# Rescheduling the GLA head's superchunk and sample-state loop across the tensor, vector and scalar engines

A Trainium2 kernel in raw Bass, reviewed for correctness before it was run.

## The reference

~~~python
import jax, jax.numpy as jnp
from jax import lax
import numpy as np
D_MODEL = 1024
BATCH = 1
SEQ = 1024
DEPTH = 2
DEC_BATCH = 8
DEC_SEQ = 8
PAST_LEN = 8192
PAGE_SIZE = 128
N_MIXERS = 2
N_POOL_LAYERS = (DEPTH + 1) // 2
N_GLA_LAYERS = DEPTH // 2
EXPAND = 2
D_INNER = EXPAND * D_MODEL
POOL_WINDOWS = (2, 4, 8, 16)
N_POOL_GROUPS = len(POOL_WINDOWS)
POOL_GROUP = D_INNER // N_POOL_GROUPS
POOL_BUF = max(POOL_WINDOWS) - 1
GLA_HEADS = 4
GLA_DK = D_MODEL // 2
GLA_DV = D_INNER
GLA_HK = GLA_DK // GLA_HEADS
GLA_HV = GLA_DV // GLA_HEADS
GLA_RANK = 16
GLA_GATE_NORM = 16.0
GLA_CHUNK = 32
GLA_IN = 2 * GLA_DK + 2 * GLA_DV + GLA_RANK
EPS = 1e-6
F32 = jnp.float32
kernel_name = 'hybrid_pool_gla_adaln_step'
def rmsnorm(x, g):
    xf = x.astype(F32)
    y = xf * lax.rsqrt(jnp.mean(xf * xf, axis=-1, keepdims=True) + EPS)
    return (y * g.astype(F32)).astype(x.dtype)
def pool_mix(u, buf, pos0, w_grp, scale):
    b, L, _ = u.shape
    ext = jnp.concatenate([buf.astype(F32), u.astype(F32)], axis=1)
    cs = jnp.concatenate([jnp.zeros((b, 1, D_INNER), F32), jnp.cumsum(ext, axis=1)], axis=1)
    cs = cs.reshape(b, POOL_BUF + L + 1, N_POOL_GROUPS, POOL_GROUP)
    pos = pos0 + jnp.arange(L)
    hi = POOL_BUF + 1
    means = []
    for gi, w in enumerate(POOL_WINDOWS):
        s = cs[:, hi:hi + L, gi] - cs[:, hi - w:hi - w + L, gi]
        cnt = jnp.minimum(pos + 1, w).astype(F32)
        means.append(s / cnt[None, :, None])
    mean = jnp.stack(means, axis=2)
    diff = mean - ext[:, POOL_BUF:].reshape(b, L, N_POOL_GROUPS, POOL_GROUP)
    mixed = jnp.einsum('blgc,gcd->blgd', diff, w_grp.astype(F32)).reshape(b, L, D_INNER)
    return mixed * scale.astype(F32), ext[:, -POOL_BUF:]
def pool_branch(h, buf, pos0, w_in, w_grp, scale, w_out):
    uz = h @ w_in
    u, z = jnp.split(uz, 2, axis=-1)
    mixed, new_buf = pool_mix(u, buf, pos0, w_grp, scale)
    y = (mixed * jax.nn.silu(z.astype(F32))).astype(h.dtype) @ w_out
    return y, new_buf.astype(buf.dtype)
def gla_recurrence(q, k, v, lg, s0):
    b, L, H, _ = q.shape
    C = GLA_CHUNK
    n = -(-L // C)
    pad = n * C - L
    def chunks(a):
        a = jnp.pad(a.astype(F32), ((0, 0), (0, pad), (0, 0), (0, 0)))
        return a.reshape(b, n, C, H, a.shape[-1]).transpose(1, 0, 3, 2, 4)
    q, k, v, lg = chunks(q), chunks(k), chunks(v), chunks(lg)
    bcum = jnp.cumsum(lg, axis=3)
    blast = bcum[:, :, :, -1:]
    q_dec = q * jnp.exp(bcum)
    k_intra = k * jnp.exp(-bcum)
    k_state = k * jnp.exp(blast - bcum)
    causal = jnp.tril(jnp.ones((C, C), bool))
    att = jnp.where(causal, jnp.einsum('nbhid,nbhjd->nbhij', q_dec, k_intra), 0.0)
    o_intra = jnp.einsum('nbhij,nbhje->nbhie', att, v)
    def step(s, inp):
        qc, kc, vc, dc = inp
        o_inter = jnp.einsum('bhid,bhde->bhie', qc, s)
        s = dc[..., None] * s + jnp.einsum('bhjd,bhje->bhde', kc, vc)
        return s, o_inter
    s_fin, o_inter = lax.scan(step, s0.astype(F32), (q_dec, k_state, v, jnp.exp(blast[:, :, :, 0])))
    o = (o_intra + o_inter).transpose(1, 0, 3, 2, 4).reshape(b, n * C, H, -1)[:, :L]
    return o, s_fin
def gla_branch(h, s0, w_in, w_gate_up, b_gate, norm_g, w_out):
    b, L, _ = h.shape
    proj = h @ w_in
    q, k, v, z, gl = jnp.split(proj, [GLA_DK, 2 * GLA_DK, 2 * GLA_DK + GLA_DV, 2 * GLA_DK + 2 * GLA_DV], axis=-1)
    lg = jax.nn.log_sigmoid((gl @ w_gate_up + b_gate).astype(F32)) / GLA_GATE_NORM
    q = q.astype(F32).reshape(b, L, GLA_HEADS, GLA_HK) * (GLA_HK ** -0.5)
    k = k.reshape(b, L, GLA_HEADS, GLA_HK)
    v = v.reshape(b, L, GLA_HEADS, GLA_HV)
    lg = lg.reshape(b, L, GLA_HEADS, GLA_HK)
    o, s_new = gla_recurrence(q, k, v, lg, s0)
    o = o * lax.rsqrt(jnp.mean(o * o, axis=-1, keepdims=True) + EPS)
    o = o.reshape(b, L, GLA_DV) * norm_g.astype(F32)
    y = (o * jax.nn.silu(z.astype(F32))).astype(h.dtype) @ w_out
    return y, s_new.astype(s0.dtype)
def run_trunk(x, c, pool_bufs, gla_states, pos0, ada_w, ada_b, norm_g, pool_w_in, pool_w_grp, pool_scale,
              pool_w_out, gla_w_in, gla_w_gate_up, gla_b_gate, gla_norm_g, gla_w_out, final_g):
    new_pool, new_gla = [], []
    cs = jax.nn.silu(c)
    for li in range(DEPTH):
        mod = cs @ ada_w[li] + ada_b[li]
        shift, scale, gate = jnp.split(mod, 3, axis=-1)
        h = rmsnorm(x, norm_g[li]) * (1.0 + scale[:, None]) + shift[:, None]
        j = li // N_MIXERS
        if li % N_MIXERS == 0:
            y, st = pool_branch(h, pool_bufs[j], pos0, pool_w_in[j], pool_w_grp[j], pool_scale[j], pool_w_out[j])
            new_pool.append(st)
        else:
            y, st = gla_branch(h, gla_states[j], gla_w_in[j], gla_w_gate_up[j], gla_b_gate[j], gla_norm_g[j], gla_w_out[j])
            new_gla.append(st)
        x = x + gate[:, None] * y
    return rmsnorm(x, final_g), jnp.stack(new_pool), jnp.stack(new_gla)
def setup_inputs(seed: int = 0) -> dict:
    key = jax.random.key(seed)
    ks = jax.random.split(key, 20)
    nrm = lambda k, s, sc: jax.random.normal(k, s, F32) * sc
    return {
        'x_prompt': nrm(ks[0], (BATCH, SEQ, D_MODEL), 1.0),
        'x_sample': nrm(ks[1], (DEC_BATCH, DEC_SEQ, D_MODEL), 1.0),
        'c_prompt': nrm(ks[2], (BATCH, D_MODEL), 1.0),
        'c_sample': nrm(ks[3], (DEC_BATCH, D_MODEL), 1.0),
        'state_pool': nrm(ks[4], (N_POOL_LAYERS, DEC_BATCH, POOL_BUF, D_INNER), 1.0),
        'state_gla': nrm(ks[5], (N_GLA_LAYERS, DEC_BATCH, GLA_HEADS, GLA_HK, GLA_HV), 1.0),
        'ada_w': nrm(ks[6], (DEPTH, D_MODEL, 3 * D_MODEL), 0.5 * D_MODEL ** -0.5),
        'ada_b': nrm(ks[7], (DEPTH, 3 * D_MODEL), 0.02),
        'norm_g': 1.0 + nrm(ks[8], (DEPTH, D_MODEL), 0.02),
        'pool_w_in': nrm(ks[9], (N_POOL_LAYERS, D_MODEL, 2 * D_INNER), D_MODEL ** -0.5),
        'pool_w_grp': nrm(ks[10], (N_POOL_LAYERS, N_POOL_GROUPS, POOL_GROUP, POOL_GROUP), POOL_GROUP ** -0.5),
        'pool_scale': 1.0 + nrm(ks[11], (N_POOL_LAYERS, D_INNER), 0.02),
        'pool_w_out': nrm(ks[12], (N_POOL_LAYERS, D_INNER, D_MODEL), D_INNER ** -0.5),
        'gla_w_in': nrm(ks[13], (N_GLA_LAYERS, D_MODEL, GLA_IN), D_MODEL ** -0.5),
        'gla_w_gate_up': nrm(ks[14], (N_GLA_LAYERS, GLA_RANK, GLA_DK), GLA_RANK ** -0.5),
        'gla_b_gate': nrm(ks[15], (N_GLA_LAYERS, GLA_DK), 0.1),
        'gla_norm_g': 1.0 + nrm(ks[16], (N_GLA_LAYERS, GLA_DV), 0.02),
        'gla_w_out': nrm(ks[17], (N_GLA_LAYERS, GLA_DV, D_MODEL), GLA_DV ** -0.5),
        'final_g': 1.0 + nrm(ks[18], (D_MODEL,), 0.02),
    }
def reference(x_prompt, x_sample, c_prompt, c_sample, state_pool, state_gla, ada_w, ada_b, norm_g,
              pool_w_in, pool_w_grp, pool_scale, pool_w_out, gla_w_in, gla_w_gate_up, gla_b_gate,
              gla_norm_g, gla_w_out, final_g):
    weights = (ada_w, ada_b, norm_g, pool_w_in, pool_w_grp, pool_scale, pool_w_out,
               gla_w_in, gla_w_gate_up, gla_b_gate, gla_norm_g, gla_w_out, final_g)
    pool0 = jnp.zeros((N_POOL_LAYERS, BATCH, POOL_BUF, D_INNER), x_prompt.dtype)
    gla0 = jnp.zeros((N_GLA_LAYERS, BATCH, GLA_HEADS, GLA_HK, GLA_HV), x_prompt.dtype)
    y_prompt, pool_prompt, gla_prompt = run_trunk(x_prompt, c_prompt, pool0, gla0, 0, *weights)
    y_sample, pool_sample, gla_sample = run_trunk(x_sample, c_sample, state_pool, state_gla, PAST_LEN, *weights)
    return (y_prompt, y_sample, pool_prompt, gla_prompt, pool_sample, gla_sample)
_drawn_inputs = setup_inputs
def setup_inputs(seed=0):
    import zlib
    import numpy as np
    out = dict(_drawn_inputs(seed))
    spreads = {}
    factors = {'pool_scale': 8.0, 'gla_norm_g': 8.0, 'final_g': 2.896}
    for name, (base, spread) in spreads.items():
        noise = np.random.default_rng([zlib.crc32(name.encode()), seed]).standard_normal(out[name].shape)
        drawn = base * np.exp(spread * noise) if base else spread * noise
        out[name] = __import__('jax').numpy.asarray(drawn.astype(out[name].dtype))
    for name, factor in factors.items():
        out[name] = (out[name] * factor).astype(out[name].dtype)
    return out
~~~

## The kernel before

This version passed the check below.

Parts that the change does not touch are left out, as marked.

~~~python
import concourse.bass as bass
from concourse import mybir
from contextlib import ExitStack
P = 128
D = 1024
DI = 2048
KD = D // P
NG = 4
GW = DI // NG
KG = GW // P
TP = 1024
NB = 8
TS = 8
NS = NB * TS
T = TP + NS
BUF = 15
SEG = BUF + TS
WE = BUF + TP + NB * SEG
SE0 = BUF + TP
RANK = 16
CH = 32
SUP = 4 * CH
NSUP = TP // SUP
EPS = 1e-6
NC_ = 1 + NB
CG = 32
NT = [(0, 364), (364, 362), (726, 362)]
N2P = TP - NT[2][0]
V_ADAB, V_NG, V_PS, V_BG, V_GN, V_FG = 0, 48, 64, 80, 84, 100
NVEC = 108
POOL_PLAN = [("U0", 1, "0"), ("U1", 1, "1"), ("U2", 1, "0"), ("U3", 1, "1"), ("Z0", 1, "0"),
             ("G01", 1, "10"), ("G23", 1, "10"), ("Z1", 1, "1"), ("Z2", 1, "0"), ("Z3", 1, "1"),
             ("O01", 1, "01"), ("O23", 1, "01"), ("O45", 1, "01"), ("O67", 1, "01")]
GLA_PLAN = [("Q", 1, "0"), ("K", 1, "1"), ("LG", 0, "0"), ("V0", 1, "1"), ("V1", 1, "0"), ("VT0", 0, "1"),
            ("V2", 1, "0"), ("VT1", 0, "1"), ("V3", 1, "0"), ("VT2", 0, "1"), ("VT3", 0, "1"),
            ("Z0", 1, "0"), ("Z1", 1, "0"), ("Z2", 1, "0"), ("ATT", 0, "1"), ("Z3", 1, "0"), ("NRM", 0, "1"),
            ("O01", 1, "01"), ("O23", 1, "01"), ("O45", 1, "01"), ("O67", 1, "01")]
FILL_START, FILL_STEP = 7, 2
MINIS = 11
class Plan:
    def __init__(self, rows):
        self.unit, self.slot, self.names, self.after = {}, {}, [], []
        self.set, self.place, self.in_set = [], [], [0, 0]
        for name, slots, sets in rows:
            self.unit[name] = len(self.set)
            for c in sets:
                self.set.append(int(c))
                self.place.append(self.in_set[int(c)])
                self.in_set[int(c)] += 1
            if slots:
                self.slot[name] = len(self.names)
                self.names.append(name)
                self.after.append(len(self.set))
        self.units, self.slots = len(self.set), len(self.names)
def trunk(nc, x_prompt, x_sample, c_prompt, c_sample, state_pool, state_gla, ada_w, ada_b, norm_g,
          pool_w_in, pool_w_grp, pool_scale, pool_w_out, gla_w_in, gla_w_gate_up, gla_b_gate,
          gla_norm_g, gla_w_out, final_g, y_prompt, y_sample, new_pool_prompt, new_gla_prompt,
          new_pool_sample, new_gla_sample):
    f32, f32r, i8 = mybir.dt.float32, mybir.dt.float32r, mybir.dt.int8
    ACT, ALU = mybir.ActivationFunctionType, mybir.AluOpType
    ds = bass.ds
    PP, GP = Plan(POOL_PLAN), Plan(GLA_PLAN)
    ctx = ExitStack()
    with ctx:
        def sb(name, shape, dt=f32, stack=ctx):
            return stack.enter_context(nc.sbuf_tensor(name, shape, dt))
        ident = sb("ident", [P, P])
        ones = sb("ones", [P, P])
        causal = sb("causal", [P, P], i8)
        causal_s = sb("causal_s", [P, NS], i8)
        seq_rows = sb("seq_rows", [P, NB])
        att_hi = sb("att_hi", [P, NS], f32r)
        vecT = sb("vecT", [P, NVEC])
        mod1 = sb("mod1", [P, 24, NC_])
        cnt_inv = sb("cnt_inv", [P, NG, 16])
        eps = sb("eps", [P, 1])
        gs_tmp = sb("gs_tmp", [P, NS])
        x_cols = sb("x_cols", [P, NSUP + 2])
        xT = sb("xT", [P, KD, T])
        oT = sb("oT", [P, KG, T])
        stage = sb("stage", [P, 2, 1024])
        w_hi = sb("w_hi", [P, 2, 1024], f32r)
        w_lo = sb("w_lo", [P, 2, 1024], f32r)
        G = sb("G", [P, WE + 1])
        PQ = sb("PQ", [P, 2560])
        SZ = sb("SZ", [P, T])
# ... lines 87 to 103 left out
        S = sb("S", [P, GW])
# ... lines 105 to 131 left out
        L = sb("L", [P, T], stack=heads)
# ... lines 133 to 173 left out
        psA = ctx.enter_context(nc.psum_tensor("psA", [P, 3, 512], f32))
        psB = ctx.enter_context(nc.psum_tensor("psB", [P, 3, 512], f32))
        ps = [psA, psB]
        psX = ctx.enter_context(nc.psum_tensor("psX", [P, 2, 512], f32))
        X = [psX[:, i, :] for i in range(2)]
        gl_out = [X[0], X[1], psA[:, 2, :]]
        ps_y = [psA[:, 0:2, :], psB[:, 0:2, :], psX[:, :, :]]
        def sem(name):
            return ctx.enter_context(nc.semaphore(name))
# ... lines 183 to 222 left out
        att_done, att_ready, o_done, o_evac = sem("att_done"), sem("att_ready"), sem("o_done"), sem("o_evac")
        kT_done, ksT_ready, upd_done, S_ready = sem("kT_done"), sem("ksT_ready"), sem("upd_done"), sem("S_ready")
        smp_arg, smp_exp, smp_ready = sem("smp_arg"), sem("smp_exp"), sem("smp_ready")
        smp_att, smp_attr, smp_kT, ksm_ready = sem("smp_att"), sem("smp_attr"), sem("smp_kT"), sem("ksm_ready")
        s0_loaded = [sem(f"s0_loaded{i}") for i in range(4)]
        s0_stored = [sem(f"s0_stored{i}") for i in range(4)]
        s0_ready, smp_upd = sem("s0_ready"), sem("smp_upd")
        S_stored = sem("S_stored")
        smp_rows_done, smp_rows_out = sem("smp_rows_done"), sem("smp_rows_out")
# ... lines 232 to 509 left out
        def _(sp):
# ... lines 511 to 573 left out
            with sp.Fori(0, NG) as g:
# ... lines 575 to 578 left out
                def store_state(b):
                    wait_apart(sp, s0_ready, g * NB + b + 1)
                    wait_apart(sp, s0_stored[b % 4], g * 32 + (b // 4) * 16 + 16)
                    sp.dma_start(new_gla_sample[0, b, ds(g, 1), :, :].rearrange("a p n -> p (a n)"), v[:, b, :])\
# ... lines 583 to 607 left out
                for s in range(NSUP + 2):
# ... lines 609 to 614 left out
                    if s == NSUP:
                        wait_apart(sp, S_ready, (g + 1) * NSUP)
                        sp.dma_start(new_gla_prompt[0, 0, ds(g, 1), :, :].rearrange("a p n -> p (a n)"), S[:])\
                            .then_inc(S_stored, 16)
# ... lines 619 to 635 left out
        def _(pool):
# ... lines 637 to 642 left out
            link(pool.memset(ident[:], 0.0))
            link(pool.affine_select(out=ident[:], in_=ident[:], compare_op=ALU.not_equal, fill=1.0, base=0,
                                    pattern=[[-1, P]], channel_multiplier=1))
            link(pool.memset(csT[:], 0.0))
            link(pool.memset(eps[:], EPS))
            pool.memset(ones[:], 1.0).then_inc(ident_ready, 1)
            link(pool.memset(causal[:], 1))
            link(pool.affine_select(out=causal[:], in_=causal[:], compare_op=ALU.is_ge, fill=0, base=0,
                                    pattern=[[1, P]], channel_multiplier=-1))
            link(pool.memset(seq_two[:], 1.0))
            link(pool.affine_select(out=seq_two[:], in_=seq_two[:], compare_op=ALU.is_ge, fill=0.0, base=0,
                                    pattern=[[-NS, 2], [-TS, NB]], channel_multiplier=1))
            link(pool.affine_select(out=seq_two[:], in_=seq_two[:], compare_op=ALU.is_ge, fill=0.0, base=TS - 1,
                                    pattern=[[NS, 2], [TS, NB]], channel_multiplier=-1))
            link(pool.tensor_tensor(seq_rows[:], seq_two[:, 0, :], seq_two[:, 1, :], ALU.add))
            causal_two = mod1[:].rearrange("p m c -> p (m c)")[:, 0:2 * NS].rearrange("p (h c) -> p h c", h=2)
            for h in range(2):
                cs3 = causal_two[:, h, :].rearrange("p (b t) -> p b t", b=NB)
                link(pool.memset(cs3, 1.0))
                link(pool.affine_select(out=cs3, in_=cs3, compare_op=ALU.is_ge, fill=0.0, base=-NS * h,
                                        pattern=[[-TS, NB], [0, TS]], channel_multiplier=1))
                link(pool.affine_select(out=cs3, in_=cs3, compare_op=ALU.is_ge, fill=0.0, base=NS * h,
                                        pattern=[[TS, NB], [1, TS]], channel_multiplier=-1))
            link(pool.tensor_tensor(causal_two[:, 0, :], causal_two[:, 0, :], causal_two[:, 1, :], ALU.add))
# ... lines 667 to 677 left out
            for j in range(4):
                link(pool.affine_select(out=sel[:], in_=sel[:], compare_op=ALU.not_equal, fill=1.0, base=-CG * j,
                                        pattern=[[-1, NC_]], channel_multiplier=1))
            pool.memset(gs_tmp[:], 0.0).then_inc(consts_ready, 1)
# ... lines 682 to 737 left out
        def _(act):
# ... lines 739 to 845 left out
            def head(g, first):
# ... lines 847 to 897 left out
                    last.then_inc(kp_exp, 1)
                    act.wait_ge(qd_arg, g * NSUP + s + 1)
                    nc.scalar.activation(qd[:], qd[:], ACT.Exp).then_inc(qd_exp, 1)
                    if s >= 1:
                        act.wait_ge(kT_done, g * NSUP + s)
                    nc.scalar.activation(ks[:], L[:, c0:c0 + SUP], ACT.Exp, scale=-1.0,
                                         bias=L[:, c0 + SUP - 1:c0 + SUP]).then_inc(ks_exp, 1)
                def exp_qs(s):
                    if s >= 1:
                        act.wait_ge(o_done, g * NSUP + s)
                    nc.scalar.activation(qs[:], L[:, s * SUP:(s + 1) * SUP], ACT.Exp).then_inc(qs_exp, 1)
                def ksT_out(s):
                    act.wait_ge(kT_done, g * NSUP + s + 1)
                    if s >= 2:
                        act.wait_ge(upd_done, g * NSUP + s - 1)
                    nc.scalar.activation(ksT[:, s % 2, :], ps[1][:, 1, 0:P], ACT.Copy).then_inc(ksT_ready, 1)
                def o_out(s):
                    if s < NSUP:
                        act.wait_ge(o_done, g * NSUP + s + 1)
                        src, c = ps[1][:, 0, :], slice(s * SUP, (s + 1) * SUP)
                    else:
                        act.wait_ge(smp_o_done, g + 1)
                        src, c = X[0][:, 256:512], slice(TP, T)
                    if s >= 2:
                        act.wait_ge(oms_done, g * (NSUP + 1) + s - 1)
                    nc.scalar.activation(sqo[s % 2][:, 0:src.shape[1]], src, ACT.Square).then_inc(osq_ready, 1)
                    nc.scalar.activation(oT[:, :, c], src.rearrange("p (e t) -> p e t", e=KG), ACT.Copy)\
                        .then_inc(o_evac if s < NSUP else smp_o_evac, 1)
                def gate_in(i):
                    u = GP.unit[f"Z{i}"]
                    act.wait_ge(L1.unit_done, units(GP, g, u + 1))
                    if i == 3:
                        act.wait_ge(gated, g * KG + 1)
                    for t, (n0, w) in enumerate(NT):
                        last = nc.scalar.activation(szT[i][:, n0:n0 + w], ps[GP.set[u]][:, t, 0:w], ACT.Silu)
                    last.then_inc(L1.evac[GP.set[u]], 1)
                def high(i):
                    act.wait_ge(gated, g * KG + i + 1)
                    nc.scalar.activation(a_hi[:, i, :], oT[:, i, :], ACT.Copy).then_inc(gated_hi, 1)
                exps(0)
                exp_qs(0)
                act.wait_ge(smp_kT, g + 1)
                nc.scalar.activation(ksT_s[:], ps[1][:, 1, 0:P], ACT.Copy).then_inc(smp_ksT, 1)
                ksT_out(0)
                exps(1)
                for s in range(NSUP):
                    if s in (0, 4):
                        gate_in(s // 4)
                    if s + 1 < NSUP:
                        ksT_out(s + 1)
                    if s + 2 < NSUP:
                        exps(s + 2)
                    o_out(s)
                    if s + 1 < NSUP:
                        exp_qs(s + 1)
                    if s in (1, 5):
                        split_slot(L1, GP, act, g, GP.slot["Z2"] + s // 4)
                gate_in(2)
                act.wait_ge(smp_rows_done, g + 1)
                nc.scalar.activation(smp_rows, X[1], ACT.Copy).then_inc(smp_rows_out, 1)
                split_slot(L1, GP, act, g, GP.slot["O01"])
                o_out(NSUP)
                act.wait_ge(oms_done, (g + 1) * (NSUP + 1))
                nc.scalar.activation(rms_cols[:, 0:NSUP], X[0][:, P:P + NSUP], ACT.Sqrt, bias=eps[:, 0:1],
                                     scale=1.0 / GW)
                nc.scalar.activation(rms_cols[0:NS, NSUP:NSUP + 1], X[0][0:NS, P + NSUP:P + NSUP + 1], ACT.Sqrt,
                                     bias=eps[0:NS, 0:1], scale=1.0 / GW).then_inc(orms_ready, 1)
                high(0)
                high(1)
                high(2)
                gate_in(3)
                split_slot(L1, GP, act, g, GP.slot["O23"])
                high(3)
                u = GP.unit["NRM"]
                act.wait_ge(L1.unit_done, units(GP, g, u + 1))
                for t, (n0, w) in enumerate(NT):
                    last = nc.scalar.activation(rms_row[:, n0:n0 + w], ps[GP.set[u]][:, t, 0:w], ACT.Copy)
                last.then_inc(L1.evac[GP.set[u]], 1)
                for j in range(GP.slot["O45"], GP.slots):
                    split_slot(L1, GP, act, g, j)
                act.sem_clear(chain_a)
            head(0, True)
            with act.Fori(1, NG) as g:
                head(g, False)
            for s in range(NSUP + 1):
                n = P if s < NSUP else NS
                act.wait_ge(yT_done, s + 1)
                if s:
                    act.wait_ge(y_sums, s)
                nc.scalar.activation(squares[0:n, :], ps_y[s % 3][0:n].rearrange("p a n -> p (a n)"), ACT.Square,
                                     accum_out=y_sum[0:n, s:s + 1]).then_inc(y_sums, 1)
                act.wait_ge(y_sums, s + 1)
                nc.scalar.activation(y_rms[0:n, s:s + 1], y_sum[0:n, s:s + 1], ACT.Sqrt, bias=eps[0:n, 0:1],
                                     scale=1.0 / D).then_inc(y_root, 1)
        @block.vector
        def _(dve):
            chain = [0]
            def link(ins):
                chain[0] += 1
                ins.then_inc(chain_v, 1)
                dve.wait_ge(chain_v, chain[0])
            def chain_restart():
                dve.wait_ge(chain_v, chain[0])
                dve.sem_clear(chain_v)
                chain[0] = 0
            for i, s in enumerate(x_order):
                n = P if s < NSUP else NS
# ... lines 1005 to 1105 left out
            with dve.Fori(0, NG) as g:
# ... lines 1107 to 1152 left out
                def state(s):
                    if s == 0:
                        dve.wait_ge(S_stored, g * 16 + 16)
                        dve.wait_ge(upd_done, g * NSUP + s + 1)
                        nc.vector.tensor_copy(S[:], ps[1][:, 2, :]).then_inc(S_ready, 1)
                    else:
                        dve.wait_ge(upd_done, g * NSUP + s + 1)
                        dve.wait_ge(S_ready, g * NSUP + s)
                        nc.vector.scalar_tensor_tensor(out=S[:], in0=S[:], scalar=dec[:, s:s + 1], in1=ps[1][:, 2, :],
                                                       op0=ALU.mult, op1=ALU.add).then_inc(S_ready, 1)
                def ks_rows(b):
                    if b >= 1:
                        dve.wait_ge(smp_upd, g * NB + b)
                    link(nc.vector.tensor_scalar(ksm[:, 0, :], ksT_s[:], seq_rows[:, b:b + 1], None, ALU.mult))
                    nc.vector.scalar_tensor_tensor(out=ksm[:, 1, :], in0=ksT_s[:], scalar=seq_rows[:, b:b + 1],
                                                   in1=ksm[:, 0, :].bitcast(f32), op0=ALU.mult,
                                                   op1=ALU.subtract).then_inc(ksm_ready, 1)
                def sample_state(b):
                    dve.wait_ge(smp_upd, g * NB + b + 1)
                    nc.vector.scalar_tensor_tensor(
                        out=v[:, b, :], in0=v[:, b, :], scalar=dec[:, NSUP + b:NSUP + b + 1], in1=ps[1][:, 2, :],
                        op0=ALU.mult, op1=ALU.add).then_inc(s0_ready, 1)
                def gate_product(i):
                    u = GP.unit[f"Z{i}"]
                    dve.wait_ge(L1.evac[0], evacs(GP, g, u))
                    nc.vector.scalar_tensor_tensor(out=oT[:, i, :], in0=oT[:, i, :],
                                                   scalar=vecT[:, ds(g * KG + (V_GN + i), 1)], in1=szT[i],
                                                   op0=ALU.mult, op1=ALU.mult).then_inc(gated, 1)
                def low(i):
                    for b in range(4):
                        if i == 0:
                            dve.wait_ge(s0_stored[b], g * 32 + 32)
                    if i >= 1:
                        for b in {1: (4,), 2: (5, 6), 3: (7,)}[i]:
                            dve.wait_ge(s0_stored[b % 4], g * 32 + 48)
                    dve.wait_ge(gated_hi, g * KG + i + 1)
                    nc.vector.tensor_tensor(a_lo[:, i, :], oT[:, i, :], a_hi[:, i, :].bitcast(f32),
                                            ALU.subtract).then_inc(L1.act_ready, 1)
                for i in range(3):
                    v_rows(i)
                dve.wait_ge(lg_ready, g + 2)
                l_end = L[:, TP + TS - 1:T:TS].unsqueeze(2).broadcast_to([P, NB, TS])
                nc.vector.tensor_tensor(ks_s[:].rearrange("p (b t) -> p b t", b=NB), l_end,
                                        L[:, TP:T].rearrange("p (b t) -> p b t", b=NB), ALU.subtract).then_inc(smp_arg, 1)
                qd_args(0)
                v_rows(3)
                dve.wait_ge(smp_exp, g + 1)
                nc.vector.tensor_tensor(qd_s, qd_s, qT[:, TP:T].rearrange("p (b t) -> p b t", b=NB), ALU.mult)
                nc.vector.tensor_tensor(ki_s[:], ki_s[:], kT[:, TP:T], ALU.mult)
                nc.vector.tensor_tensor(ks_s[:], ks_s[:], kT[:, TP:T], ALU.mult).then_inc(smp_ready, 1)
                dve.wait_ge(dec_ready, g + 1)
                scale_qk(0)
                scale_qs(0)
                wait_apart(dve, smp_att, g + 1)
                link(nc.vector.copy_predicated(att_s[:], causal_s[:], X[0][:, 0:NS]))
                link(nc.vector.tensor_copy(att_hi[:], att_s[:]))
                nc.vector.tensor_tensor(att_lo[:], att_s[:], att_hi[:].bitcast(f32),
                                        ALU.subtract).then_inc(smp_attr, 1)
                att_out(0)
                dve.wait_ge(smp_ksT, g + 1)
                qd_args(1)
                scale_qk(1)
                for s in range(NSUP + 2):
                    if s >= 2:
                        ks_rows(s - 2)
                    if s + 1 < NSUP:
                        att_out(s + 1)
                    if s + 2 < NSUP:
                        qd_args(s + 2)
                        scale_qk(s + 2)
                    if s < NSUP:
                        state(s)
                    if s + 1 < NSUP:
                        scale_qs(s + 1)
                    if s >= 2:
                        sample_state(s - 2)
                dve.wait_ge(s0_ready, (g + 1) * NB)
                dve.wait_ge(o_evac, (g + 1) * NSUP)
                dve.sem_inc(L1.evac[1], 1)
                dve.wait_ge(smp_o_evac, g + 1)
                gate_product(0)
                gate_product(1)
                dve.wait_ge(orms_ready, g + 1)
                nc.vector.reciprocal(rms_cols[:, 0:NSUP], rms_cols[:, 0:NSUP])
                link(nc.vector.reciprocal(rms_cols[0:NS, NSUP:NSUP + 1], rms_cols[0:NS, NSUP:NSUP + 1]))
                nc.vector.tensor_tensor(rms_diag[:, 0:TP].rearrange("p (s t) -> p s t", s=NSUP),
                                        ident[:].unsqueeze(1).broadcast_to([P, NSUP, P]),
                                        rms_cols[:, 0:NSUP].unsqueeze(2).broadcast_to([P, NSUP, P]), ALU.mult)
                nc.vector.tensor_scalar(rms_diag[0:NS, TP:T], ident[0:NS, 0:NS], rms_cols[0:NS, NSUP:NSUP + 1], None,
                                        ALU.mult).then_inc(odiag_ready, 1)
                low(0)
                gate_product(2)
                low(1)
                low(2)
                gate_product(3)
                low(3)
                u = GP.unit["NRM"]
                dve.wait_ge(L1.evac[GP.set[u]], evacs(GP, g, u))
                for name in ("O01", "O23", "O45", "O67"):
                    add_head(dve, g, name, chain)
                link(nc.vector.memset(G[NS:P, TP:T], 0.0))
                chain_restart()
            nc.vector.memset(gs_tmp[:], 0.0).then_inc(x_final, 1)
            dve.wait_ge(g_rows_loaded, 16)
            for s in range(NSUP + 1):
                n = P if s < NSUP else NS
                dve.wait_ge(y_root, s + 1)
                nc.vector.reciprocal(y_rms[0:n, s:s + 1], y_rms[0:n, s:s + 1]).then_inc(y_inverse, 1)
                dve.wait_ge(y_inverse, s + 1)
                nc.vector.scalar_tensor_tensor(out=y_rows[0:n, s, :], in0=ps_y[s % 3][0:n].rearrange("p a n -> p (a n)"),
                                               scalar=y_rms[0:n, s:s + 1], in1=g_rows[0:n, :], op0=ALU.mult,
                                               op1=ALU.mult).then_inc(y_evac, 1)
        @block.tensor
        def _(pe):
            pe.wait_ge(ident_ready, 1)
            pe.wait_ge(c_loaded, 32)
            for k in range(KD):
                last = nc.tensor.transpose(X[0][:, k * NC_:(k + 1) * NC_], c_rows[:, k * P:(k + 1) * P],
                                           ident[0:NC_, 0:NC_])
            last.then_inc(cT_done, 1)
            for i, s in enumerate(x_order):
                n = P if s < NSUP else NS
# ... lines 1275 to 1421 left out
            def head(g, first):
# ... lines 1423 to 1443 left out
                filled = [0]
                def fill(n):
                    for f in range(filled[0], filled[0] + n):
                        name, k = f"Z{f // KD}", f % KD
                        u = GP.unit[name]
                        if k == 0:
                            set_ready(pe, L1, GP, g, u)
                            slot_ready(pe, L1, GP, g, name)
                        last = product_step(GP.slot[name] % 2, GP.set[u], k, KD, w8, h_hi, h_lo)
                        if k == KD - 1:
                            last.then_inc(L1.unit_done, 1)
                    filled[0] += n
                def scores(s):
                    pe.wait_ge(kp_ready, g * NSUP + s + 1)
                    pe.wait_ge(qd_ready, g * NSUP + s + 1)
                    if s >= 1:
                        pe.wait_ge(att_ready, g * NSUP + s)
                    else:
                        pe.wait_ge(smp_attr, g + 1)
                    for b in range(4):
                        last = nc.tensor.matmul(X[0][:, b * CH:(b + 1) * CH], Kp[:, b, :], qd[:, b * CH:(b + 1) * CH],
                                                start=True, stop=True)
                    last.then_inc(att_done, 1)
                def key_rows(s):
                    pe.wait_ge(ks_ready, g * NSUP + s + 1)
                    if s >= 1:
                        pe.wait_ge(ksT_ready, g * NSUP + s)
                    else:
                        pe.wait_ge(smp_ksT, g + 1)
                    nc.tensor.transpose(ps[1][:, 1, 0:P], ks[:], ident[:]).then_inc(kT_done, 1)
                def output(s):
                    pe.wait_ge(att_ready, g * NSUP + s + 1)
                    if s >= 1:
                        pe.wait_ge(o_evac, g * NSUP + s)
                    for e in range(KG):
                        last = nc.tensor.matmul(ps[1][:, 0, e * P:(e + 1) * P], v[:, s, e * P:(e + 1) * P],
                                                att[:, s % 2, :], start=(e == 0), stop=(s == 0 and e == KG - 1),
                                                skip_group_check=True)
                    if s:
                        pe.wait_ge(S_ready, g * NSUP + s)
                    pe.wait_ge(qs_ready, g * NSUP + s + 1)
                    if s:
                        for e in range(KG):
                            last = nc.tensor.matmul(ps[1][:, 0, e * P:(e + 1) * P], S[:, e * P:(e + 1) * P],
                                                    qs[:], start=False, stop=(e == KG - 1), skip_group_check=True)
                    last.then_inc(o_done, 1)
                def update(s):
                    pe.wait_ge(ksT_ready, g * NSUP + s + 1)
                    if s >= 3:
                        pe.wait_ge(s0_ready, g * NB + s - 2)
                    nc.tensor.matmul(ps[1][:, 2, :], ksT[:, s % 2, :], v[:, s, :], start=True,
                                     stop=True).then_inc(upd_done, 1)
                def sample_scores():
                    set_ready(pe, L1, GP, g, GP.unit["ATT"])
                    pe.wait_ge(smp_ready, g + 1)
                    for half in (slice(0, NS), slice(NS, P)):
                        last = nc.tensor.matmul(X[0][half, 0:NS], ki_s[:], qd_s, start=True, stop=True)
                    last.then_inc(smp_att, 1)
                    for half in (slice(0, NS), slice(NS, P)):
                        last = nc.tensor.matmul(ps[1][half, 1, 0:P], ks_s[:], ident[:], start=True, stop=True)
                    last.then_inc(smp_kT, 1)
                def sample_inter(b0):
                    for b in (b0, b0 + 1):
                        pe.wait_ge(s0_loaded[b % 4], g * 32 + (b // 4) * 16 + 16)
                        first = b < 4
                        rows = slice(CG * (b % 4), CG * (b % 4) + CG)
                        c = CG * b + (TS if first else 0)
                        last = nc.tensor.matmul(X[1][rows, :], qd_cols[:, c:c + CG], v[:, b, :], start=first,
                                                stop=not first)
                    if b == NB - 1:
                        last.then_inc(smp_rows_done, 1)
                def sample_update(b):
                    pe.wait_ge(ksm_ready, g * NB + b + 1)
                    if b + 2 < NSUP:
                        pe.wait_ge(S_ready, g * NSUP + b + 3)
                    else:
                        pe.wait_ge(s0_ready, g * NB + b)
                    nc.tensor.matmul(ps[1][:, 2, :], ksm[:, 0, :], v_s[:], start=True, stop=False)
                    nc.tensor.matmul(ps[1][:, 2, :], ksm[:, 1, :], v_s[:], start=False,
                                     stop=True).then_inc(smp_upd, 1)
                def sample_out():
                    pe.wait_ge(smp_attr, g + 1)
                    for e in range(KG):
                        for part in (att_hi, att_lo):
                            nc.tensor.matmul(X[0][:, 256 + e * NS:256 + (e + 1) * NS], v_s[:, e * P:(e + 1) * P],
                                             part[:], start=(e == 0 and part is att_hi), stop=False,
                                             skip_group_check=True)
                    pe.wait_ge(smp_rows_out, g + 1)
                    for e in range(KG):
                        last = nc.tensor.matmul(X[0][:, 256 + e * NS:256 + (e + 1) * NS], smp_rows[:, e * P:(e + 1) * P],
                                                smp_order, start=False, stop=(e == KG - 1), skip_group_check=True)
                    last.then_inc(smp_o_done, 1)
                def mean_square(s):
                    n = P if s < NSUP else NS
                    pe.wait_ge(osum_ready, g * (NSUP + 1) + s + 1)
                    nc.tensor.matmul(X[0][0:n, P + s:P + s + 1], sqo[s % 2][:, 0:n], ones[:, 0:1], start=False,
                                     stop=True, skip_group_check=True).then_inc(oms_done, 1)
                for name in () if first else ("Q", "K"):
                    project(pe, L1, GP, g, name)
                log_decay()
                project(pe, L1, GP, g, "V0")
                project(pe, L1, GP, g, "V1")
                v_transpose(0)
                project(pe, L1, GP, g, "V2")
                v_transpose(1)
                project(pe, L1, GP, g, "V3")
                v_transpose(2)
                fill(3)
                v_transpose(3)
                fill(1)
                sample_scores()
                fill(1)
                scores(0)
                key_rows(0)
                fill(FILL_START - 5)
                for s in range(NSUP + 2):
                    if s <= NSUP:
                        fill(1)
                    if s + 1 < NSUP:
                        scores(s + 1)
                        key_rows(s + 1)
                    if s < NSUP:
                        output(s)
                        update(s)
                        fill(FILL_STEP - 1)
                    if 1 <= s <= NSUP:
                        pe.wait_ge(att_ready, g * NSUP + min(s + 2, NSUP))
                        mean_square(s - 1)
                    if s in (2, 4, 6, 8):
                        sample_inter(s - 2)
                    if s == NSUP + 1:
                        sample_out()
                    if s >= 2:
                        sample_update(s - 2)
                pe.sem_inc(L1.unit_done, 1)
                u = GP.unit["Z3"]
                set_ready(pe, L1, GP, g, u)
                slot_ready(pe, L1, GP, g, "Z3")
                for k in range(KD):
                    last = product_step(GP.slot["Z3"] % 2, GP.set[u], k, KD, w8, h_hi, h_lo)
                    if k == 1:
                        pe.wait_ge(smp_o_evac, g + 1)
                        mean_square(NSUP)
                last.then_inc(L1.unit_done, 1)
                u = GP.unit["NRM"]
                set_ready(pe, L1, GP, g, u)
                pe.wait_ge(odiag_ready, g + 1)
                for t, (n0, width) in enumerate(NT):
                    last = nc.tensor.matmul(ps[GP.set[u]][:, t, 0:width], ones[:], rms_diag[:, n0:n0 + width],
                                            start=True, stop=True)
                last.then_inc(L1.unit_done, 1)
                for name in ("O01", "O23", "O45", "O67"):
                    project_inner(pe, L1, GP, g, name, L1.act_ready)
            head(0, True)
            with pe.Fori(1, NG) as g:
                head(g, False)
            pe.wait_ge(x_final, 1)
            for s in range(NSUP + 1):
                n = P if s < NSUP else NS
                if s >= 3:
                    pe.wait_ge(y_evac, s - 2)
                for k in range(KD):
                    last = nc.tensor.transpose(ps_y[s % 3][0:n, k // 4, (k % 4) * P:(k % 4 + 1) * P],
                                               xT[:, k, s * P:s * P + n], ident[:])
                last.then_inc(yT_done, 1)
_INS = ["x_prompt", "x_sample", "c_prompt", "c_sample", "state_pool", "state_gla", "ada_w", "ada_b", "norm_g",
        "pool_w_in", "pool_w_grp", "pool_scale", "pool_w_out", "gla_w_in", "gla_w_gate_up", "gla_b_gate",
        "gla_norm_g", "gla_w_out", "final_g"]
_OUTS = [("y_prompt", (1, TP, D)), ("y_sample", (NB, TS, D)), ("new_pool_prompt", (1, 1, BUF, DI)),
         ("new_gla_prompt", (1, 1, NG, P, GW)), ("new_pool_sample", (1, NB, BUF, DI)),
         ("new_gla_sample", (1, NB, NG, P, GW))]
def kernel(**inputs):
    import numpy as _np
    import concourse.bacc as _bacc
    from concourse import mybir as _mybir
    from concourse.bass_utils import run_bass_kernel_spmd as _run
    nc = _bacc.Bacc("TRN2", target_bir_lowering=False, num_devices=1)
    arrays, args = {}, []
    for name in _INS:
        a = _np.ascontiguousarray(inputs[name])
        arrays[f"in_{name}"] = a
        args.append(nc.dram_tensor(f"in_{name}", a.shape, _mybir.dt.from_np(a.dtype), kind="ExternalInput").ap())
    for name, shape in _OUTS:
        args.append(nc.dram_tensor(f"out_{name}", shape, _mybir.dt.float32, kind="ExternalOutput").ap())
# ... lines 1628 to 1631 left out
~~~

## The change

The change reorders the per-superchunk work of each GLA head so that sample-state updates run earlier in a trip and the background Z products come in pairs at its end. The key rows for a sample are prepared one trip ahead. The PSUM bank shared by `update` and `sample_update` gets new waits that match the new order. On the scalar engine, the Z gates inside the loop move one trip later, and the sample rows are copied out before `gate_in(2)`, after the loop, so that `sample_out` can start sooner.

~~~diff
--- before.py
+++ after.py
@@ -34,9 +34,9 @@
 GLA_PLAN = [("Q", 1, "0"), ("K", 1, "1"), ("LG", 0, "0"), ("V0", 1, "1"), ("V1", 1, "0"), ("VT0", 0, "1"),
             ("V2", 1, "0"), ("VT1", 0, "1"), ("V3", 1, "0"), ("VT2", 0, "1"), ("VT3", 0, "1"),
             ("Z0", 1, "0"), ("Z1", 1, "0"), ("Z2", 1, "0"), ("ATT", 0, "1"), ("Z3", 1, "0"), ("NRM", 0, "1"),
             ("O01", 1, "01"), ("O23", 1, "01"), ("O45", 1, "01"), ("O67", 1, "01")]
-FILL_START, FILL_STEP = 7, 2
+FILL_START, FILL_STEP = 6, 2
 MINIS = 11
 class Plan:
     def __init__(self, rows):
         self.unit, self.slot, self.names, self.after = {}, {}, [], []
@@ -940,9 +940,9 @@
                 nc.scalar.activation(ksT_s[:], ps[1][:, 1, 0:P], ACT.Copy).then_inc(smp_ksT, 1)
                 ksT_out(0)
                 exps(1)
                 for s in range(NSUP):
-                    if s in (0, 4):
+                    if s in (1, 5):
                         gate_in(s // 4)
                     if s + 1 < NSUP:
                         ksT_out(s + 1)
                     if s + 2 < NSUP:
@@ -951,11 +951,11 @@
                     if s + 1 < NSUP:
                         exp_qs(s + 1)
                     if s in (1, 5):
                         split_slot(L1, GP, act, g, GP.slot["Z2"] + s // 4)
-                gate_in(2)
                 act.wait_ge(smp_rows_done, g + 1)
                 nc.scalar.activation(smp_rows, X[1], ACT.Copy).then_inc(smp_rows_out, 1)
+                gate_in(2)
                 split_slot(L1, GP, act, g, GP.slot["O01"])
                 o_out(NSUP)
                 act.wait_ge(oms_done, (g + 1) * (NSUP + 1))
                 nc.scalar.activation(rms_cols[:, 0:NSUP], X[0][:, P:P + NSUP], ACT.Sqrt, bias=eps[:, 0:1],
@@ -1212,21 +1212,22 @@
                 dve.wait_ge(smp_ksT, g + 1)
                 qd_args(1)
                 scale_qk(1)
                 for s in range(NSUP + 2):
-                    if s >= 2:
-                        ks_rows(s - 2)
                     if s + 1 < NSUP:
                         att_out(s + 1)
                     if s + 2 < NSUP:
                         qd_args(s + 2)
+                    if s >= 2:
+                        sample_state(s - 2)
+                    if s + 2 < NSUP:
                         scale_qk(s + 2)
                     if s < NSUP:
                         state(s)
                     if s + 1 < NSUP:
                         scale_qs(s + 1)
-                    if s >= 2:
-                        sample_state(s - 2)
+                    if 1 <= s <= NSUP:
+                        ks_rows(s - 1)
                 dve.wait_ge(s0_ready, (g + 1) * NB)
                 dve.wait_ge(o_evac, (g + 1) * NSUP)
                 dve.sem_inc(L1.evac[1], 1)
                 dve.wait_ge(smp_o_evac, g + 1)
@@ -1488,10 +1489,10 @@
                                                     qs[:], start=False, stop=(e == KG - 1), skip_group_check=True)
                     last.then_inc(o_done, 1)
                 def update(s):
                     pe.wait_ge(ksT_ready, g * NSUP + s + 1)
-                    if s >= 3:
-                        pe.wait_ge(s0_ready, g * NB + s - 2)
+                    if s >= 2:
+                        pe.wait_ge(s0_ready, g * NB + s - 1)
                     nc.tensor.matmul(ps[1][:, 2, :], ksT[:, s % 2, :], v[:, s, :], start=True,
                                      stop=True).then_inc(upd_done, 1)
                 def sample_scores():
                     set_ready(pe, L1, GP, g, GP.unit["ATT"])
@@ -1513,10 +1514,10 @@
                     if b == NB - 1:
                         last.then_inc(smp_rows_done, 1)
                 def sample_update(b):
                     pe.wait_ge(ksm_ready, g * NB + b + 1)
-                    if b + 2 < NSUP:
-                        pe.wait_ge(S_ready, g * NSUP + b + 3)
+                    if b + 2 <= NSUP:
+                        pe.wait_ge(S_ready, g * NSUP + b + 2)
                     else:
                         pe.wait_ge(s0_ready, g * NB + b)
                     nc.tensor.matmul(ps[1][:, 2, :], ksm[:, 0, :], v_s[:], start=True, stop=False)
                     nc.tensor.matmul(ps[1][:, 2, :], ksm[:, 1, :], v_s[:], start=False,
@@ -1556,26 +1557,26 @@
                 scores(0)
                 key_rows(0)
                 fill(FILL_START - 5)
                 for s in range(NSUP + 2):
-                    if s <= NSUP:
-                        fill(1)
                     if s + 1 < NSUP:
                         scores(s + 1)
                         key_rows(s + 1)
+                    if s in (2, 4, 6, 8):
+                        sample_inter(s - 2)
+                    if s >= 2:
+                        sample_update(s - 2)
                     if s < NSUP:
                         output(s)
-                        update(s)
-                        fill(FILL_STEP - 1)
                     if 1 <= s <= NSUP:
                         pe.wait_ge(att_ready, g * NSUP + min(s + 2, NSUP))
                         mean_square(s - 1)
-                    if s in (2, 4, 6, 8):
-                        sample_inter(s - 2)
+                    if s < NSUP:
+                        update(s)
                     if s == NSUP + 1:
                         sample_out()
-                    if s >= 2:
-                        sample_update(s - 2)
+                    if s <= NSUP:
+                        fill(FILL_STEP)
                 pe.sem_inc(L1.unit_done, 1)
                 u = GP.unit["Z3"]
                 set_ready(pe, L1, GP, g, u)
                 slot_ready(pe, L1, GP, g, "Z3")
~~~

## The check

The check is the build for the chip, then a run in the instruction-level simulator with its race detector on. The run must end, and the outputs must be finite and agree with the reference within bounds. The ways it can end:

A. it passes
B. a data race: two accesses to the same memory (SBUF, PSUM or DRAM) that nothing orders, a PSUM bank conflict among them
C. a semaphore race: a wait that different increments can meet, or an increment or clear that is not ordered with a wait and can change what the wait sees
D. deadlock or hang: instructions wait on each other for ever, whether the build finds the cycle, the simulator stops, or the run times out
E. NaN or inf turns up in an output or on the way
F. wrong values: finite, but they differ from the reference by more than the check allows
G. a read of memory that was never written or still holds another tile's data, or an access out of bounds
H. the build refuses the kernel: no space, an operand or instruction that the hardware rules do not allow, or a check of the builder such as low-precision accumulation
I. the chip stops the program with an error

## The review, before the run

**Fill count.** Before the loop, 3+1+1+`fill(FILL_START - 5)` gives 6. Trips 0..8 add 2 each, for a total of 24 = 3·KD. Z0 ends in trip 0, Z1 runs over trips 1..4 and Z2 over trips 5..8. `gate_in(0)` at ACT trip 1 needs PE trip 0, and `gate_in(1)` at ACT trip 5 needs PE trip 4. The set waits for Z1 and Z2 come at the ends of PE trips 1 and 5. No cycle.

**psB bank 2.** The PE order is update(0), update(1), su(0), update(2), su(1), …, update(7), su(6), su(7), where su is `sample_update`.
- su(b) waits for `S_ready` b+2, so state(b+1) has read the bank. This holds up to b=6.
- su(7) waits for `s0_ready` 7.
- update(s) for s>=2 waits for `s0_ready` s-1, which is sample_state(s-2). `output(s)` has already waited for `S_ready` s.
- The DVE reads follow the same order. Safe.

**ksm.** ks_rows(b) now runs at DVE trip b+1 and waits for `smp_upd` b. That is su(b-1), issued in PE trip b+1 and already awaited by sample_state(b-1). Safe.

**v and s0 loads.** `sample_inter(s-2)` needs the loads for samples s-2 and s-1. Their v slots are last read as values by `update(s-1)`, in the trip before. It still precedes su(s-2), so `smp_upd` still covers sample_state's read and write of v. The SP load code is hidden, but any load gated on `upd_done` fits.

**X[0].** `mean_square(s-1)` keeps its `att_ready` wait and still follows scores(s+1), so the bank and the cleared written-bits are as before. `sample_out` still comes after `mean_square(7)`.

**Deadlock.** In trip s, PE needs state(s-1), scale_qs(s) and ks_rows(s-2) from DVE trip s-1. DVE needs scores(s+1), su(s-2) and update(s), in the order PE issues them. ACT `o_out(s)` needs `oms_done` s-1, which is mean_square(s-2). No cycle found.

**smp_rows.** `smp_rows_done` no longer implies that `mean_square(7)` has finished. This matters only if `smp_rows` shares memory with `sqo[1]`, and the allocation is hidden. A small risk.

**unit_done, the least trusted place.** After the loop, `pe.sem_inc(L1.unit_done, 1)` stands in for the ATT unit. It carries no engine completion. The Trainium skill's PSUM page says a semaphore operation runs on the sequencer, which waits for earlier instructions to be dispatched, not completed. The kernel respects this on DVE, where `dve.wait_ge(s0_ready, (g + 1) * NB)` precedes `dve.sem_inc(L1.evac[1], 1)`.

Let N be the `unit_done` count through Z2. ACT's `gate_in(2)` waits for N. The Nth increment should be the last Z2 matmul, and `sem_inc` should be N+1.

In the old order, Z2's last product came first in trip 8, ahead of su(6). su(7) waited for `s0_ready` 7, which follows su(6)'s completion and therefore Z2's. ACT also ran `gate_in(2)` before `smp_rows`, so `smp_rows_out` proved the same thing.

The change removes both chains. Z2's last product is now at the end of trip 8, after sample_inter(6), su(6) and mean_square(7). What PE awaits between it and `sem_inc`:
- `ksm_ready` 8 comes from ks_rows(7), which needs su(6).
- `s0_ready` 7 comes from sample_state(6), which needs su(6).
- `smp_attr` is old.
- `smp_rows_out` now precedes `gate_in(2)` on ACT and needs only sample_inter(6).

None of these follows Z2's last matmul. Formally `sem_inc` can be the Nth increment, and `gate_in(2)` could then read psA while Z2 is being written. The split of O01 could overwrite Z2's weights in the same way. Matmul increments complete in order among themselves, but this one is not attached to a matmul. A detector that separates sequencer from engine completion reports a wait that two increments can meet. One that credits plain program order on PE passes it.

Numerics, shapes and operand types are unchanged.

A 0.40, B 0.06, C 0.43, D 0.06, E 0.01, F 0.02, G 0.01, H 0.005, I 0.005

Forecast: C

## The result

The version failed with a semaphore race.

~~~text
SemaphoreRace: Activation (I-2144) waits for semaphore $180 gla_unit_done >= 17, which can be met by PE (I-7687) (incremented it to 17) and also by PE (I-7706) (incremented it to 18): on hardware the wait may pass after either.
~~~

## The repair

A later version passed the same check. Against the failing version:

~~~diff
--- before.py
+++ after.py
@@ -1570,18 +1570,19 @@
                     if 1 <= s <= NSUP:
                         pe.wait_ge(att_ready, g * NSUP + min(s + 2, NSUP))
                         mean_square(s - 1)
                     if s < NSUP:
                         update(s)
                     if s == NSUP + 1:
                         sample_out()
                     if s <= NSUP:
                         fill(FILL_STEP)
+                pe.wait_ge(L1.evac[0], evacs(GP, g, GP.unit["Z2"]))
                 pe.sem_inc(L1.unit_done, 1)
                 u = GP.unit["Z3"]
                 set_ready(pe, L1, GP, g, u)
                 slot_ready(pe, L1, GP, g, "Z3")
                 for k in range(KD):
                     last = product_step(GP.slot["Z3"] % 2, GP.set[u], k, KD, w8, h_hi, h_lo)
                     if k == 1:
                         pe.wait_ge(smp_o_evac, g + 1)
                         mean_square(NSUP)
~~~

## Why

**The lines.** `gla_unit_done` counts finished PE units. Those printed for Z0 to Z3 and NRM ride on the unit's last matmul. ATT's comes from the bare `pe.sem_inc(L1.unit_done, 1)` after the superchunk loop. On ACT, `gate_in(2)` waits for the unit before it, Z2: `act.wait_ge(L1.unit_done, units(GP, g, u + 1))`. In `GLA_PLAN`, ATT directly follows Z2.

**Which instructions collide.** In the failing version the fills make 6 steps before the loop and 2 in each of trips 0 to 8. That is 24, or 3·KD, so Z2's last matmul ends trip 8. In head 0, PE's printed code then issues:
- trip 9, `sample_update(7)`: two waits, two matmuls;
- trip 9, `sample_out()`: one wait, 8 matmuls (4 values of `e`, two parts), one wait, 4 matmuls;
- the `sem_inc`.

That is 18 instructions, then the `sem_inc` as the nineteenth. The message names PE I-7687 and I-7706, which are 19 apart. So the increment to 17 is Z2's last matmul and the increment to 18 is the `sem_inc`. The plan alone would give Z2 a count of 14. `units` is not printed, so the offset of 3 is unexplained.

**Why it passed before.** Fills made 7 steps ahead of the loop, and Z2's last product opened trip 8. ACT ran `gate_in(2)` before the `smp_rows` copy that increments `smp_rows_out`. PE waits for `smp_rows_out` in `sample_out`, ahead of the `sem_inc`. So the `sem_inc` could not run until ACT's wait had passed and Z2 had finished. Separately, `sample_update(7)` waits for `s0_ready` 7. That needs `sample_update(6)`, which came after Z2's last product.

**What the change removed.** `gate_in(2)` moved below the copy, so `smp_rows_out` says nothing about it. `fill(FILL_STEP)` moved to the trip's end, so Z2's last matmul follows `sample_update(6)`, and `s0_ready` 7 says nothing about Z2's end. The remaining waits there, `smp_attr` and `ksm_ready` 8, do not depend on Z2's end either. No wait that PE passes there orders the `sem_inc` after ACT's wait or after Z2's completion.

**The repair.** Its only line is `pe.wait_ge(L1.evac[0], evacs(GP, g, GP.unit["Z2"]))`, ahead of the `sem_inc`. Z2 is in set 0, and the last activation of `gate_in(2)` makes that increment by `last.then_inc(L1.evac[GP.set[u]], 1)`. Once it arrives, ACT's wait has passed and Z2's product is finished and read. The increment to 18 can no longer meet the wait for 17. This is a real ordering, so it cures the fault. It closes no cycle: `gate_in(2)` needs Z2 and, before it on ACT, `smp_rows_done`, both issued in trip 8.

The repaired version passed with the rest of the new schedule in place. The new thresholds in `update` and `sample_update`, the earlier `ks_rows` and `sample_state`, and the later `gate_in(0)` and `gate_in(1)` are therefore not the cause of this failure.

**Not settled.**
- Both orderings were lost in one change. Whether moving only `gate_in(2)`, or only the fill, would be reported is not run.
- The message does not say whether the checker objects because the wait had not passed, or because Z2's completion was not ordered with the `sem_inc`. The repair supplies both.
- ACT I-2144 is not tied to a source line. `gate_in(2)` fits; a wait inside the `split_slot` of O01, whose slot has Z2's parity, might have the same threshold.

## On a chip

It could do harm: the Trainium skill's PSUM page says semaphore operations run on the sequencer, which waits for earlier instructions to be dispatched, not completed, so the `sem_inc` could stand in for Z2's increment while Z2's last matmuls are in flight. `gate_in(2)` could then read psA before or during those writes; a read that meets a write in one bank and quadrant is, by that page, a collision error with wrong data. This rests on that page and the code; no chip run is shown.

## The review in hindsight

The forecast was right, and the review named the place. The deciding step was to list what PE awaits between Z2's last matmul and the `sem_inc`, and to find that "None of these follows Z2's last matmul." It also found both lost orderings: the fill moved past `sample_update(6)`, and `gate_in(2)` moved below the copy that raises `smp_rows_out`.

One step was right but could have gone further. The review says of the old ACT order that "`smp_rows_out` proved the same thing", meaning Z2's completion. It proved more: that ACT's own wait had already passed. The message speaks of a wait that a later increment can also meet, though it does not say which missing proof the checker objects to. Asking whether the waiter had passed before the next increment might have made the case firmer than 0.43 against 0.40.

## What to carry to other kernels

When work is reordered around a bare semaphore increment, list every wait its engine passes before it and check whether they still prove either of two things: that the previous counted work has completed, or that every waiter for the previous value has passed. A wait placed for another purpose, as `smp_rows_out` was here, may carry that ordering silently and lose it when the other engine's lines swap. Here, waiting for the consumer's own evacuation count just before the increment proved that Z2's product had completed and that `gate_in(2)`'s wait had passed; elsewhere, check that this count rises only after the consumer's wait has passed, and look for other waiters on the same value.
